# A change to a kernel

A Trainium2 kernel in raw Bass. Each change is traced through the code before it is run; then its result is given, and at the end why.

## The inputs

From the reference program:

~~~python
D_MODEL = 1024
BATCH = 1
SEQ = 512
DEPTH = 2
DEC_BATCH = 1
DEC_SEQ = 32
PAST_LEN = 128
CHUNK = 64
BAND_CHUNKS = 8
HEAD_DIM = 64
A_HEADS = 8
B_HEADS = 8
B_KEY_DIM = 64
B_VAL_DIM = 64
D_A = A_HEADS * HEAD_DIM
D_B = B_HEADS * B_KEY_DIM
AB_IN = 3 * D_A + 4 * D_B
REL_CLIP = 128
HGRN_BLOCK = 16
CONV_WIDTH = 3
N_GROUPS = 4
EXPERTS_PER_GROUP = 8
N_EXPERTS = N_GROUPS * EXPERTS_PER_GROUP
TOP_K_IN_GROUP = 2
D_EXPERT = 256
N_AB = (DEPTH + 1) // 2
N_C = DEPTH // 2
RMS_EPS = 1e-6
NEG_INF = -1e30
kernel_name = "chunk_band_hgrn2_shortconv_hmoe_step"
_drawn_inputs = setup_inputs
def setup_inputs(seed: int = 0) -> dict:
    key = jax.random.key(seed)
    ks = jax.random.split(key, 32)
    f32 = jnp.float32
    nrm = lambda k, shape, scale: jax.random.normal(k, shape, f32) * scale
    L_A = min(BAND_CHUNKS * CHUNK, PAST_LEN)
    return {
        "x_prompt": nrm(ks[0], (BATCH, SEQ, D_MODEL), 1.0),
        "x_sample": nrm(ks[1], (DEC_BATCH, DEC_SEQ, D_MODEL), 1.0),
        "cache_a_k": nrm(ks[2], (N_AB, DEC_BATCH, L_A, A_HEADS, HEAD_DIM), 1.0),
        "cache_a_v": nrm(ks[3], (N_AB, DEC_BATCH, L_A, A_HEADS, HEAD_DIM), 1.0),
        "state_hgrn": nrm(ks[4], (N_AB, DEC_BATCH, B_HEADS, B_KEY_DIM, B_VAL_DIM), 0.3),
        "state_conv": nrm(ks[5], (N_C, DEC_BATCH, CONV_WIDTH - 1, D_MODEL), 0.5),
        "norm_mix": 1.0 + nrm(ks[6], (DEPTH, D_MODEL), 0.01),
        "norm_ffn": 1.0 + nrm(ks[7], (DEPTH, D_MODEL), 0.01),
        "w_in_ab": nrm(ks[8], (N_AB, D_MODEL, AB_IN), D_MODEL ** -0.5),
        "w_out_ab": nrm(ks[9], (N_AB, D_A + D_B, D_MODEL), (D_A + D_B) ** -0.5),
        "q_norm": 1.0 + nrm(ks[10], (N_AB, HEAD_DIM), 0.01),
        "k_norm": 1.0 + nrm(ks[11], (N_AB, HEAD_DIM), 0.01),
        "rel_bias": nrm(ks[12], (N_AB, A_HEADS, 2 * REL_CLIP + 1), 0.1),
        "hgrn_lb_logits": nrm(ks[13], (N_AB + 1, D_B), 0.5),
        "hgrn_out_norm": 1.0 + nrm(ks[14], (N_AB, D_B), 0.01),
        "w_in_c": nrm(ks[15], (N_C, D_MODEL, 3 * D_MODEL), D_MODEL ** -0.5),
        "conv_w": nrm(ks[16], (N_C, CONV_WIDTH, D_MODEL), CONV_WIDTH ** -0.5),
        "w_out_c": nrm(ks[17], (N_C, D_MODEL, D_MODEL), D_MODEL ** -0.5),
        "w_group": nrm(ks[18], (DEPTH, D_MODEL, N_GROUPS), D_MODEL ** -0.5),
        "b_group": nrm(ks[19], (DEPTH, N_GROUPS), 0.01),
        "w_expert": nrm(ks[20], (DEPTH, D_MODEL, N_EXPERTS), D_MODEL ** -0.5),
        "b_expert": nrm(ks[21], (DEPTH, N_EXPERTS), 0.01),
        "w1": nrm(ks[22], (DEPTH, N_EXPERTS, D_MODEL, D_EXPERT), D_MODEL ** -0.5),
        "w3": nrm(ks[23], (DEPTH, N_EXPERTS, D_MODEL, D_EXPERT), D_MODEL ** -0.5),
        "w2": nrm(ks[24], (DEPTH, N_EXPERTS, D_EXPERT, D_MODEL), D_EXPERT ** -0.5),
    }
def setup_inputs(seed=0):
    import zlib
    import numpy as np
    out = dict(_drawn_inputs(seed))
    spreads = {}
    factors = {}
    for name, (base, spread) in spreads.items():
        noise = np.random.default_rng([zlib.crc32(name.encode()), seed]).standard_normal(out[name].shape)
        drawn = base * np.exp(spread * noise) if base else spread * noise
        out[name] = __import__('jax').numpy.asarray(drawn.astype(out[name].dtype))
    for name, factor in factors.items():
        out[name] = (out[name] * factor).astype(out[name].dtype)
    return out
~~~

## The kernel

This version passes the check below. Parts that the changes do not touch are left out, as marked.

~~~python
from contextlib import ExitStack
import numpy as np
import concourse.bass as bass
from concourse import mybir
F32 = mybir.dt.float32
F32R = mybir.dt.float32r
BF16 = mybir.dt.bfloat16
I32 = mybir.dt.int32
U32 = mybir.dt.uint32
ALU = mybir.AluOpType
ACT = mybir.ActivationFunctionType
AX = mybir.AxisListType
P = 128
D = 1024
KT = D // P
SEQ, DEC, PAST = 512, 32, 128
T = SEQ + DEC
NC = 5
ROWS = [128, 128, 128, 128, 32]
HALF = T // 2
NH, HD = 8, 64
DA = NH * HD
CH = 64
REL = 128
BLK = 16
PAIR = 2 * BLK
NPR = T // PAIR
EPS = 1e-6
NG, EPG = 4, 8
NE = NG * EPG
DE = 256
CAP = 64
ROUNDS = -(-T // CAP)
NR = NG + NE
CONV_BANKS = [6, 4, 0, 6, 4]
GROUPS = [4, 3, 5, 6, 0, 1, 2]
HG = DA // 2
UNITS = [NC, NC, 4, 4, 4, 4, 4, 4, NC, NC, NC, NC, NC, NC]
UNIT_END = [sum(UNITS[:n + 1]) for n in range(14)]
FIRST = [end - units for end, units in zip(UNIT_END, UNITS)]
SHARED = range(FIRST[6], FIRST[11])
UNIT_BANK = [u % 2 if u in SHARED else u % 4 for u in range(UNIT_END[-1])]
MASKED = -1e30
DROP = 35
LOW = 32
SLOTS = [[2, 3, 0, 1, 4, 5], [0, 1, 2, 3, 4, 5]]
OQ = 4
OW = D // OQ
def hmoe_step(nc, x_prompt, x_sample, cache_a_k, cache_a_v, state_hgrn, state_conv, norm_mix, norm_ffn,
# ... lines 50 to 53 left out
    KB = 1024
    BASE = 16512
    def at(name, kb, shape, dt=F32):
        return nc.alloc_sbuf_tensor_at(name, shape, dt, offset=BASE + int(kb * KB))
    def sem(name):
        return ctx.enter_context(nc.semaphore(name))
    with ctx:
        H = at("H", 0, [P, NC, D])
# ... lines 62 to 68 left out
        def small(name, n, dt=F32):
            nonlocal sm
            t = at(name, sm, [P, n], dt)
            sm += -(-n * 4 // 32) * 32 / KB
            return t
# ... lines 74 to 109 left out
        RING = 36
        w13 = [at(f"w13_{s}", RING + 24 * s, [P, 2, KT, DE]) for s in range(6)]
        w2s = [at(f"w2_{s}", RING + 24 * s + 16, [P, 2, D]) for s in range(6)]
        XN = at("XN", 132, [P, NC, D])
        XF = at("XF", 152, [P, NC, D])
        XT = [at(f"XT{l}", RING + 24 * SLOTS[l][3], [P, KT, T]) for l in range(2)]
        MISC = 169
# ... lines 117 to 121 left out
        HI = RING + 48
# ... lines 123 to 155 left out
        OUT_W = [[(152, 160), (RING + 32, RING + 40), (152, 160), (172, 180)],
# ... lines 157 to 165 left out
        MOE = 180
# ... lines 167 to 185 left out
        earlier = at("earlier", MOE + 4.625, [P, 2, NC, NE])
# ... lines 187 to 200 left out
        UW = 2 + SEQ + 2 + DEC
# ... lines 202 to 207 left out
        banks = ctx.enter_context(nc.psum_tensor("banks", [P, 8, 512], F32))
        bank = [banks[:, i, :] for i in range(8)]
        revs_dram = nc.dram_tensor("rev_bias_copies", [NH, 32, 640], F32, kind="Internal").ap()
        x_dram = [nc.dram_tensor(f"x_rows{i}", [T, D], F32, kind="Internal").ap() for i in range(2)]
        y_dram = [nc.dram_tensor(f"y_rows{i}", [2 * T * 2, 512], F32, kind="Internal").ap() for i in range(2)]
# ... lines 213 to 252 left out
        NXT = 2 * NC
        PAIRS = NE // 2
        def state_of(g):
            return g if g < NPR - 1 else NPR
        block = ctx.enter_context(nc.Block())
        def fetched(l, e):
            s = SLOTS[l][e % 6]
            return l * len([j for j in range(NE) if SLOTS[0][j % 6] == s]) + e // 6 + 1
        def out_arrived(l, q):
            return wo_in[(0, 1, 0, 2)[q]], 16 * ((2 * l + q // 2 + 1) if q % 2 == 0 else l + 1)
        def freed(unit, b):
            return len([u for u in range(unit + 1) if UNIT_BANK[u] == b])
        class Chain:
            def __init__(self, eng, done):
                self.eng, self.done, self.n = eng, done, 0
            def __call__(self, ins):
                self.n += 1
                ins.then_inc(self.done, 1)
                self.eng.wait_ge(self.done, self.n)
        def bc(ap, shape):
            return ap.to_broadcast(shape)
# ... lines 274 to 276 left out
            def x_load(c):
                src = x_prompt[0, c * P:(c + 1) * P, :] if c < 4 else x_sample[0, :, :]
                sp.dma_start(H[0:ROWS[c], c, :], src).then_inc(rows_in[c], 16)
            def group_load(n, parts=1):
                first = GROUPS[n // 2] * DA + (n % 2) * HG
                kt = KT // parts
                for i in range(parts):
                    sp.dma_start(wab[n % 3][:, i * kt:(i + 1) * kt, :],
                                 w_in_ab[0, i * kt * P:(i + 1) * kt * P, first:first + HG].rearrange("(k p) n -> p k n", p=P)).then_inc(half_in if i < parts - 1 else wab_in[n % 3], 16)
# ... lines 286 to 326 left out
            def out_load(l, q):
                w = (w_out_ab, w_out_c)[l]
                sp.dma_start(wo[l][q][:], w[0, :, q * OW:(q + 1) * OW].rearrange("(k p) n -> p k n", p=P)).then_inc(out_arrived(l, q)[0], 16)
# ... lines 330 to 332 left out
            def w13_load(l, e, s, done):
                for part, w in enumerate((w1, w3)):
                    sp.dma_start(w13[s][:, part, :, :], w[l, bass.ds(e, 1)].rearrange("e (p k) f -> p (e k) f", p=P)).then_inc(done, 16)
            def w2_load(l, e, s, done):
                sp.dma_start(w2s[s][:], w2[l, bass.ds(e, 1)].rearrange("e (a p) n -> p (e a) n", p=P)).then_inc(done, 16)
            def expert_load(l, e, part):
                s = SLOTS[l][e % 6]
                if part == 0:
                    w13_load(l, e, s, w13_in[s])
                else:
                    w2_load(l, e, s, w2_in[s])
            def first_load(l, j):
                for part in range(2):
                    expert_load(l, j, part)
            def router_load(l):
                sp.dma_start(wr[:, :, 0:NG], w_group[l].rearrange("(p k) n -> p k n", p=P)).then_inc(wr_in, 16)
                sp.dma_start(wr[:, :, NG:NR], w_expert[l].rearrange("(p k) n -> p k n", p=P)).then_inc(wr_in, 16)
                sp.dma_start(biasr[:, 0:NG], b_group[l:l + 1, :].partition_broadcast(P)).then_inc(wr_in, 16)
                sp.dma_start(biasr[:, NG:NR], b_expert[l:l + 1, :].partition_broadcast(P)).then_inc(wr_in, 16)
            wcv = w_in_c[0].rearrange("(k p) (a m n) -> a m p k n", p=P, a=3, n=P)
            def conv_load(m, s):
                for a in range(3):
                    sp.dma_start(wc[s][:, :, a, :], wcv[a, bass.ds(m, 1)].rearrange("m p k n -> p (m k) n")).then_inc(wc_in[s], 16)
# ... lines 356 to 448 left out
            def tri(t, view, pattern, base, mult, op, fill=0.0):
                tie(pool.affine_select(out=view, in_=view, compare_op=op, fill=fill, base=base, pattern=pattern,
                                       channel_multiplier=mult))
# ... lines 452 to 482 left out
            def split(raw, hi, lo):
                for r, x, y in zip(raw, hi, lo):
                    last = pool.tensor_copy(x, r)
                last.then_inc(w_hi, 1)
                pool.wait_ge(w_hi, split.n + 1)
                for r, x, y in zip(raw, hi, lo):
                    last = pool.tensor_tensor(y, r, x.bitcast(F32), ALU.subtract)
                last.then_inc(w_lo, 1)
                split.n += 1
# ... lines 492 to 502 left out
                def fetch(i, index, done):
                    pool.indirect_dma_start(xr[i][:, :], None, x_dram[l][:, :], bass.IndirectOffsetOnAxis(ap=index.bitcast(U32), axis=0),
                                            bounds_check=T - 1, oob_is_err=False).then_inc(done, 16)
                def scatter(i, index, done):
                    pool.indirect_dma_start(y_dram[l][:, :], bass.IndirectOffsetOnAxis(ap=index.bitcast(U32), axis=0),
                                            ys[i][:, :], None, bounds_check=4 * T - 1, oob_is_err=False).then_inc(done, 16)
# ... lines 509 to 539 left out
        def _(pe):
            def idle_products(b, count):
                for _ in range(count):
                    pe.matmul(bank[b][:, 0:P], ident[:], ident[:], start=True, stop=True)
            def norm_transpose(n, c):
                if n % 2 == 1 and c == 4:
                    idle_products(1, 6)
                pe.wait_ge(xn_ok, NC * n + c + 1)
                if n == 0 and c == 0:
                    pe.wait_ge(pool_c, zeroed[0])
                low = 6 if c % 2 == 0 else 4
                if n == 2:
                    low = CONV_BANKS[c]
                if n == 0 and c > 1:
                    pe.wait_ge(xt_d, NC * n + c - 1)
                if n == 2 and c > 2:
                    pe.wait_ge(xt_d, NC * n + c - 2)
                for half in range(2):
                    if n % 2 == 1 and c > 1:
                        pe.wait_ge(xt_a if half == 0 else xt_d, NC * n + c - 1)
                    for kk in range(4):
                        k = 4 * half + kk
                        last = pe.transpose(bank[low + half][:, kk * P:kk * P + ROWS[c]], (XN, XF)[n % 2][0:ROWS[c], c, k * P:(k + 1) * P],
                                            ident[0:ROWS[c], 0:ROWS[c]])
                    last.then_inc(xt_mm, 1)
            def norm_transposes(n):
                for c in range(NC):
                    norm_transpose(n, c)
# ... lines 568 to 583 left out
                def term(w, x, k, **flags):
                    if 2 <= n < 8:
                        return pe.matmul(out, w[:, k, cols], x[:, k, t], **flags)
                    return pe.matmul(out, x[:, k, t], w[:, k, :], **flags)
# ... lines 588 to 612 left out
            def rows_T(i):
                kind, c = divmod(i, NC)
                src = (q_tok, k_tok)[kind]
                pe.wait_ge(qk_ok, 2 * NC * kind + NC + c + 1)
                if i >= 2:
                    pe.wait_ge(qkT_ok, i - 1)
                else:
                    pe.wait_ge(zt_ok, NC)
                for m in range(4):
                    last = pe.transpose(bank[6 + i % 2][:, m * P:m * P + ROWS[c]], src[0:ROWS[c], c, m * P:(m + 1) * P],
                                        ident[0:ROWS[c], 0:ROWS[c]])
                last.then_inc(qkT_mm, 1)
            def hgrn_keys(c):
                if c == 0:
                    pe.wait_ge(hg_ok, 2)
                if c >= 2:
                    pe.wait_ge(ko_ok, c - 1)
                for m in range(4):
                    last = pe.transpose(bank[6 + c % 2][0:ROWS[c], m * P:(m + 1) * P], kinT[:, m, c * P:c * P + ROWS[c]], ident[:])
                last.then_inc(ko_mm, 1)
# ... lines 633 to 684 left out
            def hgrn_T(c):
                n = ROWS[c]
                pe.wait_ge(zt_ok, c + 1)
                pe.wait_ge(st_ok, min(c + 2, NC))
                for m in range(4):
                    last = pe.transpose(bank[2][:, m * P:m * P + n], ot[0:n, m * P:(m + 1) * P], ident[0:n, 0:n])
                last.then_inc(zt_mm, 1)
# ... lines 692 to 712 left out
            NP = NC * NH // 2
            def cached_T():
                pe.wait_ge(cache_in, 32)
                for m in range(4):
                    last = pe.transpose(bank[7][:, m * P:(m + 1) * P], kc[:, m * P:(m + 1) * P], ident[:])
                last.then_inc(kc_mm, 1)
# ... lines 719 to 723 left out
                else:
                    pe.wait_ge(qkT_ok, 2 * NC)
                    for b in range(4):
                        pe.wait_ge(z_free[b], freed(UNIT_END[-1] - 1, b))
                if c == 4:
                    pe.wait_ge(kc_ok, 1)
                heads = [slice(64 * par, 64 * par + 64) for par in range(2)]
                for par, head in enumerate(heads):
                    q = qT[head, c, m, 0:n]
                    if c < 4:
                        pe.matmul(bank[par][:, 0:P * (c + 1)], q, kT[head, m, 0:P * (c + 1)], start=True, stop=True).then_inc(s_mm, 1)
                    else:
                        pe.matmul(bank[par][0:DEC, 0:PAST], q, kcT[head, m, :], start=True, stop=True)
                        pe.matmul(bank[par][0:DEC, PAST:PAST + DEC], q, kT[head, m, SEQ:T], start=True, stop=True).then_inc(s_mm, 1)
            def keys(c):
                return [(P * j, P) for j in range(c + 1)] if c < 4 else [(0, PAST), (PAST, DEC)]
            def probs_T(j):
                c = j // 4
                n = ROWS[c]
                for par in range(2):
                    pe.wait_ge(p_ok, 2 * j + par + 1)
                    if j > 0:
                        pe.wait_ge(pT_a if par == 0 else pT_d, j)
                    for b, (k0, nk) in enumerate(keys(c)):
                        last = pe.transpose(bank[2 + par][0:nk, b * P:b * P + n], pr[par][0:n, k0:k0 + nk], ident[0:n, 0:n])
                    last.then_inc(pT_mm, 1)
            def values(j):
                c, m = divmod(j, 4)
                n = ROWS[c]
                pe.wait_ge(pT_a, j + 1)
                pe.wait_ge(pT_d, j + 1)
                if m == 0 and c == 1:
                    pe.wait_ge(zB_ok, NC)
                if m == 0 and c >= 2:
                    pe.wait_ge(zn_ok, c - 1)
                for b, (k0, nk) in enumerate(keys(c)):
                    v = va[:, b, :] if c < 4 else (vc[:, :], va[0:DEC, 4, :])[b]
                    for par in range(2):
                        h = 2 * m + par
                        last = pe.matmul(bank[4 + c % 2][64 * par:64 * par + 64, m * P:m * P + n], v[:, h * HD:(h + 1) * HD],
                                         prT[par][0:nk, b, 0:n], start=b == 0, stop=b == len(keys(c)) - 1)
                last.then_inc(pv_mm, 1)
            def sums_along(c):
                n = ROWS[c]
                pe.wait_ge(dg_ok, c + 1)
                if c > 0:
                    pe.wait_ge(rb_ok, c)
                for par in range(2):
                    last = pe.matmul(bank[6][64 * par:64 * par + 64, :].rearrange("p (m t) -> p m t", m=4)[:, :, 0:n],
                                     ones[0:n, 0:64], dg[0:n, par, :, 0:n], start=True, stop=True)
                last.then_inc(rb_mm, 1)
            for t in range(NP + 2):
                if t < NP:
                    scores(t)
                if 1 <= t <= NP:
                    probs_T(t - 1)
                if 2 <= t <= NP + 1:
                    values(t - 2)
                if t >= 5 and (t - 5) % 4 == 0:
                    sums_along((t - 5) // 4)
                if t == 8:
                    cached_T()
            def project_out(n, z, w, split_ok, splits):
                for i in range(OQ * NC):
                    s, c = divmod(i, NC)
                    if c == 0:
                        pe.wait_ge(split_ok, splits + s)
                    if i < NC:
                        z.arrived(c)
                    if i >= 4:
                        pe.wait_ge(op_add, OQ * NC * n + i - 3)
                    for k in range(KT):
                        for j, (a, b) in enumerate(((0, 0), (1, 0), (0, 1))):
                            last = pe.matmul(bank[i % 4][0:ROWS[c], 0:OW], z(a, k)[:, c * P:c * P + ROWS[c]], w(b, k, s),
                                             start=k == 0 and j == 0, stop=k == KT - 1 and j == 2)
                    last.then_inc(op_mm, 1)
                    if s == OQ - 1 and c >= 2:
                        norm_transpose(2 * n + 1, c - 2)
            def z_ab(part, k):
                return ((zA_hi, zA_lo), (zB_hi, zB_lo))[k // 4][part][:, k % 4, :]
            z_ab.arrived = lambda c: pe.wait_ge(zA_ok, c + 1)
            pe.wait_ge(z_lo, 1)
            project_out(0, z_ab, lambda part, k, s: (wo_hi, wo_lo)[part][0][s][:, k, :], w_lo, 15)
            def mixture(l):
                for c in (3, 4):
                    norm_transpose(2 * l + 1, c)
                pe.wait_ge(xt_a, NC * (2 * l + 2))
                pe.wait_ge(xt_d, NC * (2 * l + 2))
                pe.wait_ge(op_add, OQ * NC * (l + 1))
                pe.wait_ge(wr_in, 64 * (l + 1))
                for k in range(KT):
                    for p0, t in ((0, slice(0, 2 * P)), (64, slice(2 * P, T))):
                        last = pe.matmul(bank[0][p0:p0 + NR, 0:t.stop - t.start], wr[:, k, :], XT[l][:, k, t], start=k == 0, stop=k == KT - 1)
                last.then_inc(lg_mm, 1)
                pe.wait_ge(lgT_ok, 2 * l + 2)
                for c in range(NC):
                    p0, t0 = (0, c * P) if c < 2 else (64, (c - 2) * P)
                    last = pe.transpose(bank[2 + p0 // 64][0:ROWS[c], c * NR:(c + 1) * NR], lgT[p0:p0 + NR, t0:t0 + ROWS[c]], ident[p0:p0 + NR, p0:p0 + NR])
                last.then_inc(lg_mm, 1)
                idle_products(4, 26)
                pe.wait_ge(msk_ok, l + 1)
                mask = maskb[:].rearrange("p c n -> p (c n)")
                pe.matmul(bank[1][:, 0:NC * NE], upper_b[:], mask, start=True, stop=False)
                for j in range(1, NC):
                    last = pe.matmul(bank[1][:, j * NE:NC * NE], ones_b[:], mask[:, 0:(NC - j) * NE], start=False, stop=j == NC - 1)
                last.then_inc(rk_mm, 1)
                def tables(i):
                    if i == 0:
                        pe.matmul(bank[2][:, 0:4 * NE], base_l[:], base_r[:], start=True, stop=False)
                    for c in range(NC):
                        last = pe.matmul(bank[2][:, 0:4 * NE], hot_slot[:, NC * i + c, :], row_of[:, i, c, :],
                                         start=False, stop=i == 1 and c == NC - 1)
                    return last
                idle_products(4, 11)
                pe.wait_ge(sel_ok, 2 * l + 1)
                tables(0)
                pe.wait_ge(sel_ok, 2 * l + 2)
                tables(1).then_inc(tb_mm, 1)
                def gathered_T(i, done):
                    for half in range(2):
                        for kk in range(4):
                            k = 4 * half + kk
                            last = pe.transpose(bank[half][:, kk * P:(kk + 1) * P], xr[i][:, k * P:(k + 1) * P], ident[:])
                        last.then_inc(done, 1)
                def hidden(s, i, ab, hb, done):
                    for k in range(KT):
                        for f in range(2):
                            last = pe.matmul(bank[hb][64 * f:64 * f + 64, 0:2 * P].rearrange("p (w j) -> p w j", w=2),
                                             xgT[i][:, k, 64 * ab:64 * ab + 64],
                                             w13[s][:, :, k, f * P:(f + 1) * P], start=k == 0, stop=k == KT - 1)
                    last.then_inc(done, 1)
                def hidden_T(ab, done):
                    pe.transpose(bank[5][:, ab * P:(ab + 1) * P], hh[ab][:], ident[:]).then_inc(done, 1)
                def rows_out(s, ab, done):
                    for f in range(2):
                        for n in range(2):
                            last = pe.matmul(bank[6 + ab][64 * n:64 * n + 64, :], hT[ab][:, 64 * f:64 * f + 64],
                                             w2s[s][:, f, n * 512:(n + 1) * 512], start=f == 0, stop=f == 1)
                    last.then_inc(done, 1)
                E = l * NE
                G = l * PAIRS
                idle_products(4, 22)
                pe.wait_ge(xr_in[0], 16 * (PAIRS // 2 * l + 1))
                gathered_T(0, g_mm)
                pe.wait_ge(rk_ok, l + 1)
                pe.matmul(bank[2][0:1, P:2 * P], c1[7][:, 0:1], ident[:], start=True, stop=True).then_inc(cm_mm, 1)
                for u_ in range(PAIRS):
                    i = u_ % 2
                    pair = [2 * u_, 2 * u_ + 1]
                    pe.wait_ge(xg_a, G + u_ + 1)
                    pe.wait_ge(xg_d, G + u_ + 1)
                    for ab, e in enumerate(pair):
                        pe.wait_ge(w13_in[SLOTS[l][e % 6]], 32 * fetched(l, e))
                        pe.wait_ge(hh_ok, E + e + 1)
                        hidden(SLOTS[l][e % 6], i, ab, 3 + ab, h_mm)
                    pe.wait_ge(hh_ok, E + 2 * u_ + 3)
                    hidden_T(0, t_mm)
                    if u_ + 1 < PAIRS:
                        pe.wait_ge(xr_in[1 - i], 16 * (PAIRS // 2 * l + (u_ + 1) // 2 + 1))
                        gathered_T(1 - i, g_mm)
                    pe.wait_ge(hh_ok, E + 2 * u_ + 4)
                    pe.wait_ge(ht_ok, E + 2 * u_ + 1)
                    hidden_T(1, t_mm)
                    for ab, e in enumerate(pair):
                        pe.wait_ge(ht_ok, E + e + 1)
                        pe.wait_ge(w2_in[SLOTS[l][e % 6]], 16 * fetched(l, e))
                        pe.wait_ge(ys_ok, E + e + 1)
                        rows_out(SLOTS[l][e % 6], ab, y_mm)
                pe.wait_ge(cnt_ok, l + 1)
                pe.wait_ge(ys_ok, NE * (l + 1) + 2)
                most = pe.value_load(cnt_i[0:1, l:l + 1], min_val=0, max_val=T)
                o = ov[l]
                with pe.If(most > CAP), pe.Fori(0, ROUNDS - 1) as r:
                    with pe.If(most > CAP * r + CAP):
                        pe.wait_ge(o["sel"], r * (NE + 2) + 2)
                        for i in range(2):
                            last = tables(i)
                        last.then_inc(o["mm"], 1)
                        with pe.Fori(0, NE) as e:
                            n = r * NE + e
                            pe.wait_ge(o["xr"], n * 16 + 16)
                            gathered_T(1, o["mm"])
                            pe.wait_ge(o["hid"], r * (3 * NE + 1) + e * 3 + 2)
                            pe.wait_ge(o["w"], n * 48 + 48)
                            hidden(3, 0, 0, 3, o["mm"])
                            pe.wait_ge(o["hid"], r * (3 * NE + 1) + e * 3 + 3)
                            hidden_T(0, o["mm"])
                            pe.wait_ge(o["hid"], r * (3 * NE + 1) + e * 3 + 4)
                            rows_out(3, 0, o["mm"])
            mixture(0)
            def conv_terms(s, half, a):
                for k in range(KT):
                    for j, (w, x) in enumerate(((wc_hi, xc_hi), (wc_hi, xc_lo), (wc_lo, xc_hi))):
                        last = pe.matmul(bank[3 * half + a][:, 0:HALF], w[s][:, k, a, :], x[:, k, half * HALF:(half + 1) * HALF],
                                         start=k == 0 and j == 0, stop=k == KT - 1 and j == 2)
                if a == 2:
                    last.then_inc(c_mm, 1)
            def frames_ready(c):
                pe.wait_ge(xt_a, NC * 2 + c)
                pe.wait_ge(xt_d, NC * 2 + c)
            for c in range(3):
                norm_transpose(2, c)
            pe.wait_ge(wc_lo_ok, 1)
            frames_ready(3)
            for a in range(3):
                if a == 2:
                    norm_transpose(2, 3)
                    norm_transpose(2, 4)
                conv_terms(0, 0, a)
            frames_ready(NC)
            for a in range(3):
                conv_terms(0, 1, a)
            for m in range(1, KT):
                pe.wait_ge(wc_lo_ok, m + 1)
                for half in range(2):
                    pe.wait_ge(cg_ok, 2 * m + half + 1)
                    for a in range(3):
                        conv_terms(m % 2, half, a)
            def z_c(part, k):
                return g_lo[:, k, :] if part == 1 else g_hi[k // 4][:, k % 4, :]
            z_c.arrived = lambda c: pe.wait_ge(z_lo, 1 + 2 * (KT - 1) + (1 if c < 2 else 2))
            project_out(1, z_c, lambda part, k, s: (wo_hi, wo_lo)[part][1][s][:, k, :], w_lo, 15 + OQ)
            mixture(1)
        @block.scalar
        def _(act):
            act.nop().then_inc(ys_ok, 2)
            def square(n, c):
                if n == 0:
                    act.wait_ge(rows_in[c], 16)
                    if c == NC - 1:
                        act.wait_ge(const_ok, 1)
                else:
                    act.wait_ge(h_ok, NC * (n - 1) + c + 1)
                act.activation(junk[:], H[:, c, :], ACT.Square, accum_out=ssq[:, c:c + 1]).then_inc(sq_done, 1)
                act.wait_ge(sq_done, NC * n + c + 1)
                act.activation(rms[:, c:c + 1], ssq[:, c:c + 1], ACT.Sqrt, bias=epsc[:, 0:1], scale=1.0 / D).then_inc(rt_ok, 1)
            def squares(n):
                for c in range(NC):
                    square(n, c)
            def xt_copy(n, c, half, done):
                act.wait_ge(xt_mm, NXT * n + 2 * c + half + 1)
                act.activation(XT[n // 2][:, 4 * half:4 * half + 4, c * P:c * P + ROWS[c]],
                               bank[6 - 2 * (c % 2) + half][:, :].rearrange("p (k t) -> p k t", k=4)[:, :, 0:ROWS[c]], ACT.Copy).then_inc(done, 1)
            def group_hi(n):
                if n < 14:
                    act.wait_ge(wab_in[n % 3], 16 * (n // 3 + 1))
                    act.activation(wab_hi[n % 3][:], wab[n % 3][:], ACT.Copy).then_inc(w_hi, 1)
            def first_hi(half):
                k = slice(half * KT // 2, (half + 1) * KT // 2)
                act.wait_ge((half_in, wab_in[0])[half], 16)
                return act.activation(wab_hi[0][:, k, :], wab[0][:, k, :], ACT.Copy)
            def mixer_in_hi(n, chunks=range(NC)):
                for c in chunks:
                    low = 6 - 2 * (c % 2) if n == 0 else CONV_BANKS[c]
                    for half in range(2):
                        act.wait_ge(xt_mm, NXT * n + 2 * c + half + 1)
                        last = act.activation(xc_hi[:, 4 * half:4 * half + 4, c * P:c * P + ROWS[c]],
                                              bank[low + half][:, :].rearrange("p (k t) -> p k t", k=4)[:, :, 0:ROWS[c]], ACT.Copy)
                    last.then_inc(xt_a, 1)
            act.wait_ge(pool_c, zeroed[0])
            act.activation(warm[:], epsc[:], ACT.Sqrt)
            square(0, 0)
            first_hi(0)
            mixer_in_hi(0, [0])
            first_hi(1).then_inc(w_hi, 1)
            square(0, 1)
            for c in range(2, NC):
                square(0, c)
                mixer_in_hi(0, [c - 1])
                if c == 3:
                    group_hi(1)
            mixer_in_hi(0, [NC - 1])
            group_hi(2)
            group_hi(3)
            act.wait_ge(lbm_ok, 1)
            act.activation(lbe[:], lbe[:], ACT.Exp).then_inc(lbe_ok, 1)
            def hgrn_key_rows(c):
                n = ROWS[c]
                act.wait_ge(ko_mm, c + 1)
                act.activation(kr[c][0:n, :], bank[6 + c % 2][0:n, :], ACT.Copy).then_inc(ko_ok, 1)
            def hgrn_square(c):
                n = ROWS[c]
                act.wait_ge(o_mm, c + 1)
                if c > 0:
                    act.wait_ge(hms_ok, c)
                act.activation(osq[0:n, :].rearrange("p (q n) -> p q n", q=2), banks[0:n, 6:8, 0:256], ACT.Square).then_inc(osq_ok, 1)
            def hgrn_root(c):
                n = ROWS[c]
                act.wait_ge(hms_ok, c + 1)
                if c > 0:
                    act.wait_ge(zt_ok, c)
                act.activation(oms[0:n, :], oss[0:n, :], ACT.Sqrt, bias=epsc[0:n, 0:1], scale=1.0 / HD).then_inc(orms_ok, 1)
            for n in range(6):
                if n > 0:
                    group_hi(n + 3)
                if n == 2:
                    act.wait_ge(f_ok, 5)
                    act.activation(fT[:], fT[:], ACT.Ln).then_inc(ln_ok, 1)
                if n == 3:
                    act.wait_ge(cum_ok, 6)
                    act.activation(fT[:], cumT[:], ACT.Exp).then_inc(exp_ok, 1)
                    act.activation(cumT[:], cumT[:], ACT.Exp, scale=-1.0).then_inc(exp_ok, 1)
                    act.activation(dec[:], dec[:], ACT.Exp).then_inc(exp_ok, 1)
                dst, fn = ((fT, ACT.Sigmoid), (qdecT, ACT.Silu), (gateT, ACT.Silu))[n // 2]
                for b in range(4):
                    un = FIRST[n + 2] + b
                    m, half = 2 * (n % 2) + b // 2, b % 2
                    act.wait_ge(z_mm, un + 1)
                    act.activation(dst[:, m, half * HALF:(half + 1) * HALF], bank[UNIT_BANK[un]][:, 0:HALF], fn).then_inc(z_free[UNIT_BANK[un]], 1)
                    if 1 <= un - SHARED.start <= NC:
                        hgrn_key_rows(un - SHARED.start - 1)
            for i in range(4 * NC):
                un = 34 + i
                n = ROWS[i % NC]
                if i % NC == 0:
                    group_hi(9 + i // NC)
                act.wait_ge(z_mm, un + 1)
                if i >= 4:
                    act.wait_ge(qms_ok, i - 3)
                b, c = UNIT_BANK[un], i % NC
                sl, heads = 4 * (i % 4), NH // 2
                if i == 2 * NC:
                    act.wait_ge(rb_dma, 32)
                    act.wait_ge(o_mm, 3)
                for h in range(heads):
                    last = act.activation(qsq[i % 2][0:n, h * HD:(h + 1) * HD], bank[b][0:n, h * HD:(h + 1) * HD], ACT.Square,
                                          accum_out=hss[0:n, sl + h:sl + h + 1])
                last.then_inc(qsq_ok, 1)
                lo = (i // NC % 2) * HG
                act.activation((q_tok if i < 2 * NC else k_tok)[0:n, c, lo:lo + HG], bank[b][0:n, 0:HG], ACT.Copy).then_inc(z_free[b], 1)
                act.wait_ge(qsq_ok, i + 1)
                act.activation(hms[0:n, sl:sl + heads], hss[0:n, sl:sl + heads], ACT.Sqrt, bias=epsc[0:n, 0:1], scale=1.0 / HD).then_inc(qrt_ok, 1)
                if i // 3 < NC and i % 3 == 0:
                    hgrn_square(i // 3)
                if i // 3 < NC and i % 3 == 1:
                    hgrn_root(i // 3)
            for i in range(2 * NC):
                un, (hh_, c) = 54 + i, divmod(i, NC)
                if c == 0:
                    group_hi(13 + hh_)
                act.wait_ge(z_mm, un + 1)
                act.activation(va[0:ROWS[c], c, hh_ * HG:(hh_ + 1) * HG], bank[UNIT_BANK[un]][0:ROWS[c], 0:HG], ACT.Copy).then_inc(z_free[UNIT_BANK[un]], 1)
                act.wait_ge(z_free[UNIT_BANK[un]], freed(un, UNIT_BANK[un]))
                act.nop().then_inc(v_ok, 1)
            NP = NC * NH // 2
            def soft(i):
                c, n = i // NH, ROWS[i // NH]
                w = P * (c + 1) if c < 4 else PAST + DEC
                act.wait_ge(s_ok, i + 1)
                if i >= 2:
                    act.wait_ge(pT_mm, i - 1)
                act.activation(pr[i % 2][0:n, 0:w], sneg[i % 2][0:n, 0:w], ACT.Exp, bias=nmaxs[0:n, i:i + 1], scale=-1.0,
                               accum_out=rsum[0:n, i:i + 1]).then_inc(p_ok, 1)
            def prob_copy(j):
                c = j // 4
                act.wait_ge(pT_mm, 2 * j + 1)
                if j > 0:
                    act.wait_ge(pv_mm, j)
                if c < 4:
                    act.activation(prT[0][:, 0:c + 1, :], bank[2][:, 0:P * (c + 1)].rearrange("p (k t) -> p k t", t=P), ACT.Copy).then_inc(pT_a, 1)
                else:
                    tie(act.activation(prT[0][:, 0, 0:DEC], bank[2][:, 0:DEC], ACT.Copy))
                    act.activation(prT[0][0:DEC, 1, 0:DEC], bank[2][0:DEC, P:P + DEC], ACT.Copy).then_inc(pT_a, 1)
            tie = Chain(act, ach)
            for t in range(NP + 4):
                if t >= 6 and (t - 6) % 4 == 0:
                    c = (t - 6) // 4
                    act.wait_ge(rb_mm, c + 1)
                    if c > 0:
                        act.wait_ge(zn_ok, c)
                    act.activation(rb[:, :, 0:ROWS[c]], bank[6][:, :].rearrange("p (m t) -> p m t", m=4)[:, :, 0:ROWS[c]],
                                   ACT.Copy).then_inc(rb_ok, 1)
                if t >= 7 and (t - 7) % 4 == 0:
                    c = (t - 7) // 4
                    act.wait_ge(zn_ok, c + 1)
                    act.activation(zA_hi[:, :, c * P:c * P + ROWS[c]], zA[:, :, 0:ROWS[c]], ACT.Copy).then_inc(zAh_ok, 1)
                if t < NP:
                    soft(2 * t)
                if 1 <= t <= NP:
                    prob_copy(t - 1)
                if t < NP:
                    soft(2 * t + 1)
                if t == 1:
                    act.wait_ge(zB_ok, NC)
                    act.activation(zB_hi[:], zB[:], ACT.Copy).then_inc(z_hi, 1)
                if t == 9:
                    act.wait_ge(kc_mm, 1)
                    act.activation(kcT[:], bank[7][:, :].rearrange("p (m t) -> p m t", m=4), ACT.Copy).then_inc(kc_ok, 1)
            def out_hi(l, q):
                act.wait_ge(*out_arrived(l, q))
                act.activation(wo_hi[l][q][:], wo[l][q][:], ACT.Copy).then_inc(w_hi, 1)
            def mixture(l):
                if l == 0:
                    act.wait_ge(w_lo, 15)
                for q in range(1, OQ):
                    out_hi(l, q)
                for c in range(NC):
                    square(2 * l + 1, c)
                    if c >= 2:
                        xt_copy(2 * l + 1, c - 2, 0, xt_a)
                        xt_copy(2 * l + 1, c - 2, 1, xt_d)
                xt_copy(2 * l + 1, 3, 0, xt_a)
                xt_copy(2 * l + 1, 3, 1, xt_d)
# ... lines 1127 to 1133 left out
                E = l * NE
                def xg_low(i):
                    return act.activation(xgT[i][:, 0:4, :].rearrange("p k s -> p (k s)"), bank[0][:, :], ACT.Copy)
# ... lines 1137 to 1163 left out
            def conv_hi(m):
                act.wait_ge(wc_in[m % 2], 48 * (m // 2 + 1))
                act.activation(wc_hi[m % 2][:], wc[m % 2][:], ACT.Copy).then_inc(wc_hi_ok, 1)
            def conv_out_hi(q):
                out_hi(1, q)
# ... lines 1169 to 1188 left out
        def _(dve):
# ... lines 1190 to 1192 left out
            def by_rows(ap):
                return ap.rearrange("p (q k) -> p q k", k=KT)
            def norm(n, c):
                gain = gmix if n % 2 == 0 else gffn
                dve.wait_ge(rt_ok, NC * n + c + 1)
                tie(dve.reciprocal(rstd[:, c:c + 1], rms[:, c:c + 1]))
                if c == 0:
                    dve.wait_ge(gmix_in if n % 2 == 0 else gffn_in, 16 * (n // 2 + 1 + n % 2))
                x, h, g = (XN, XF)[n % 2][:, c, :], H[:, c, :], gain[:]
                if n % 2 == 1:
                    x, h, g = x.rearrange("p (k q) -> p q k", k=KT), by_rows(h), by_rows(g)
                dve.scalar_tensor_tensor(x, h, rstd[:, c:c + 1], g, ALU.mult, ALU.mult).then_inc(xn_ok, 1)
            def xt_high(n, c):
                dve.wait_ge(xt_mm, NXT * n + 2 * c + 2)
                dve.tensor_copy(XT[n // 2][:, 4:8, c * P:c * P + ROWS[c]],
                                bank[7 - 2 * (c % 2)][:, :].rearrange("p (k t) -> p k t", k=4)[:, :, 0:ROWS[c]]).then_inc(xt_d, 1)
            def mixer_in_lo(n, lo, chunks=range(NC)):
                for c in chunks:
                    low, t = 6 - 2 * (c % 2) if n == 0 else CONV_BANKS[c], slice(c * P, c * P + ROWS[c])
                    dve.wait_ge(xt_a, NC * n + c + 1)
                    for half in range(2):
                        last = dve.tensor_tensor(lo[:, 4 * half:4 * half + 4, t],
                                                 bank[low + half][:, :].rearrange("p (k t) -> p k t", k=4)[:, :, 0:ROWS[c]],
                                                 xc_hi[:, 4 * half:4 * half + 4, t].bitcast(F32), ALU.subtract)
                    last.then_inc(xt_d, 1)
            def vb_copy(hh_, c):
                un = FIRST[hh_] + c
                dve.wait_ge(z_mm, un + 1)
                dve.tensor_copy(vb[0:ROWS[c], c, hh_ * HG:(hh_ + 1) * HG], bank[un % 4][0:ROWS[c], 0:HG]).then_inc(z_free[un % 4], 1)
# ... lines 1222 to 1282 left out
            def hgrn_mask(c):
                n = ROWS[c]
                dve.wait_ge(a_mm, c + 1)
                for par in range(2):
                    last = dve.copy_predicated(am[c][0:n, par, :, :],
                                               bc(tri_mask[0:n, :].bitcast(U32).unsqueeze(1), [n, 4, PAIR]),
                                               bank[2 + 2 * (c % 2) + par][0:n, 0:4 * PAIR].rearrange("p (m t) -> p m t", m=4))
                last.then_inc(a_ok, 1)
            def hgrn_sums(c):
                n = ROWS[c]
                dve.wait_ge(osq_ok, c + 1)
                dve.tensor_reduce(oss[0:n, :], osq[0:n, :].rearrange("p (h v) -> p h v", h=NH), AX.X, ALU.add).then_inc(hms_ok, 1)
            def hgrn_norm(c):
                n = ROWS[c]
                dve.wait_ge(orms_ok, c + 1)
                tie(dve.reciprocal(ors[0:n, :], oms[0:n, :]))
                if c > 0:
                    dve.wait_ge(zt_mm, c)
                dve.tensor_tensor(ot[0:n, :].rearrange("p (m q v) -> p q m v", m=4, q=2),
                                  banks[0:n, 6:8, 0:256].rearrange("p q (m v) -> p q m v", m=4),
                                  bc(ors[0:n, :].rearrange("p (q m) -> p q m", q=2).unsqueeze(3), [n, 2, 4, HD]), ALU.mult).then_inc(zt_ok, 1)
            def hgrn_gate(c):
                n = ROWS[c]
                t = slice(c * P, c * P + n)
                dve.wait_ge(zt_mm, c + 1)
                dve.tensor_tensor(zB[:, :, t], bank[2].rearrange("p (m t) -> p m t", m=4)[:, :, 0:n],
                                  gateT[:, :, t], ALU.mult).then_inc(zB_ok, 1)
# ... lines 1310 to 1367 left out
            def rows_T(i):
                kind, c = divmod(i, NC)
                src = bank[6 + i % 2][:, :].rearrange("p (m t) -> p m t", m=4)[:, :, 0:ROWS[c]]
                dst = kT[:, :, c * P:c * P + ROWS[c]] if kind else qT[:, c, :, 0:ROWS[c]]
                dve.wait_ge(qkT_mm, i + 1)
                if kind:
                    dve.tensor_copy(dst, src).then_inc(qkT_ok, 1)
                else:
                    dve.tensor_scalar(dst, src, qgain[:, 0:1], None, ALU.mult).then_inc(qkT_ok, 1)
# ... lines 1377 to 1380 left out
            NP = NC * NH // 2
            def score_max(i):
                c, h = divmod(i, NH)
                n = ROWS[c]
                w, b0 = (P * (c + 1), 384 - P * c) if c < 4 else (PAST + DEC, 256)
                dve.wait_ge(s_mm, i + 1)
                if i >= 2:
                    dve.wait_ge(p_ok, i - 1)
                dve.tensor_tensor_reduce(out=sneg[i % 2][0:n, 0:w], in0=bank[i % 2][0:n, 0:w], in1=bias[0:n, h, b0:b0 + w],
                                         scale=-1.0, scalar=-MASKED, op0=ALU.add, op1=ALU.min,
                                         accum_out=nmaxs[0:n, i:i + 1]).then_inc(s_ok, 1)
            def prob_copy(j):
                c = j // 4
                dve.wait_ge(pT_mm, 2 * j + 2)
                if j > 0:
                    dve.wait_ge(pv_mm, j)
                if c < 4:
                    dve.tensor_copy(prT[1][:, 0:c + 1, :], bank[3][:, 0:P * (c + 1)].rearrange("p (k t) -> p k t", t=P)).then_inc(pT_d, 1)
                else:
                    tie(dve.tensor_copy(prT[1][:, 0, 0:DEC], bank[3][:, 0:DEC]))
                    dve.tensor_copy(prT[1][0:DEC, 1, 0:DEC], bank[3][0:DEC, P:P + DEC]).then_inc(pT_d, 1)
            def sums_diagonal(c):
                n = ROWS[c]
                sl = slice((c % 2) * NH, (c % 2 + 1) * NH)
                dve.wait_ge(p_ok, NH * (c + 1))
                tie(dve.reciprocal(rinv[0:n, sl], rsum[0:n, c * NH:(c + 1) * NH]))
                if c > 0:
                    dve.wait_ge(rb_mm, c)
                dve.tensor_tensor(dg[0:n, :, :, 0:n], bc(ident[0:n, 0:n].unsqueeze(1).unsqueeze(1), [n, 2, 4, n]),
                                  bc(rinv[0:n, sl].rearrange("p (m q) -> p q m", q=2).unsqueeze(3), [n, 2, 4, n]), ALU.mult).then_inc(dg_ok, 1)
            def heads_norm(c):
                n = ROWS[c]
                dve.wait_ge(pv_mm, 4 * (c + 1))
                dve.wait_ge(rb_ok, c + 1)
                dve.tensor_tensor(zA[:, :, 0:n], bank[4 + c % 2][:, :].rearrange("p (m t) -> p m t", m=4)[:, :, 0:n],
                                  rb[:, :, 0:n], ALU.mult).then_inc(zn_ok, 1)
            def heads_lo(c):
                n = ROWS[c]
                dve.wait_ge(zAh_ok, c + 1)
                dve.tensor_tensor(zA_lo[:, :, c * P:c * P + n], zA[:, :, 0:n],
                                  zA_hi[:, :, c * P:c * P + n].bitcast(F32), ALU.subtract).then_inc(zA_ok, 1)
# ... lines 1422 to 1437 left out
            def out_lo(l, q):
                dve.wait_ge(w_hi, 15 + OQ * l + q)
                dve.tensor_tensor(wo_lo[l][q][:], wo[l][q][:], wo_hi[l][q][:].bitcast(F32), ALU.subtract).then_inc(w_lo, 1)
# ... lines 1441 to 1469 left out
                def first_max(v, w, rev, eq, key, hot, top):
                    tie(dve.tensor_reduce(top, v, AX.X, ALU.max))
                    tie(dve.tensor_tensor(eq, v, bc(top.unsqueeze(2), [P, NC, w]), ALU.is_equal))
                    tie(dve.tensor_tensor(key, eq, bc(rev.unsqueeze(1), [P, NC, w]), ALU.mult))
                    tie(dve.tensor_reduce(c1[1][:], key, AX.X, ALU.max))
                    tie(dve.tensor_tensor(hot, key, bc(c1[1][:].unsqueeze(2), [P, NC, w]), ALU.is_equal))
# ... lines 1476 to 1523 left out
            def hot_slots(i):
                full = [P, NC, 2 * CAP]
                return dve.tensor_tensor(hot_slot[:, NC * i:NC * i + NC, :], bc(rank[:, NC * i:NC * i + NC].unsqueeze(2), full),
                                         bc(slot_no[:].unsqueeze(1), full), ALU.is_equal)
            def row_numbers():
                return dve.scalar_tensor_tensor(yidx[:], found[:, 0:NE], 2.0 * LOW, found[:, 3 * NE:4 * NE], ALU.mult, ALU.add)
            def mixture(l):
                route(l)
                E = l * NE
                def xg_high(i, b=1):
                    return dve.tensor_copy(xgT[i][:, 4 * b:4 * b + 4, :].rearrange("p k s -> p (k s)"), bank[b][:, :])
# ... lines 1535 to 1594 left out
            def combine(l, c):
                n = ROWS[c]
                dve.wait_ge(rows_in[c], 16 + 32 * (l + 1))
                h = H[0:n, c, :]
                for i in range(2):
                    tie(dve.scalar_tensor_tensor(h, yab[c][0:n, i, :], gate[i][0:n, c:c + 1], h, ALU.mult, ALU.add))
                dve.nop().then_inc(h_ok, 1)
            def conv_lo(m):
                s = m % 2
                dve.wait_ge(wc_hi_ok, m + 1)
                dve.tensor_tensor(wc_lo[s][:], wc[s][:], wc_hi[s][:].bitcast(F32), ALU.subtract).then_inc(wc_lo_ok, 1)
            def conv_out_lo(q):
                out_lo(1, q)
            def conv_g_lo(m, half):
                t = slice(half * HALF, (half + 1) * HALF)
                dve.wait_ge(z_hi, 1 + 2 * m + half + 1)
                tie(dve.tensor_tensor(g_lo[:, m, t], gst[:, half, :], g_hi[m // 4][:, m % 4, t].bitcast(F32), ALU.subtract))
                dve.nop().then_inc(z_lo, 1)
# ... lines 1613 to 1640 left out
_INS = ['x_prompt', 'x_sample', 'cache_a_k', 'cache_a_v', 'state_hgrn', 'state_conv', 'norm_mix', 'norm_ffn', 'w_in_ab',
        'w_out_ab', 'q_norm', 'k_norm', 'rel_bias', 'hgrn_lb_logits', 'hgrn_out_norm', 'w_in_c', 'conv_w', 'w_out_c',
        'w_group', 'b_group', 'w_expert', 'b_expert', 'w1', 'w3', 'w2']
_OUTS = [(1, SEQ, D), (1, DEC, D), (1, 1, SEQ, NH, HD), (1, 1, SEQ, NH, HD), (1, 1, PAST, NH, HD), (1, 1, PAST, NH, HD),
         (1, 1, NH, HD, HD), (1, 1, NH, HD, HD), (1, 1, 2, D), (1, 1, 2, D)]
def kernel(**inputs):
# ... lines 1647 to 1652 left out
    for name in _INS:
        a = _np.ascontiguousarray(inputs[name])
        arrays[f"in_{name}_dram"] = a
        args.append(nc.dram_tensor(f"in_{name}_dram", a.shape, _mybir.dt.from_np(a.dtype), kind="ExternalInput").ap())
    for i, shape in enumerate(_OUTS):
        args.append(nc.dram_tensor(f"out_{i}_dram", shape, _mybir.dt.float32, kind="ExternalOutput").ap())
# ... lines 1659 to 1662 left out
~~~

## The check

Each version is built for the chip and then run in the instruction-level simulator with its race detector on. The run must end, and the outputs must be finite and agree with the reference within bounds. A version can fail by a data race, a semaphore race, a deadlock, NaN or inf, wrong values, a read of memory that it has not written, or a refusal by the build. The simulator fills memory that was never written with NaN and refuses most reads of bytes that still belong to an earlier tile. The race detector takes semaphore waits and drains, with what follows from them, as order. Queue order serves between TensorE's matmuls and transposes, except in the row-tile case below; on another engine it does not order a compute instruction's write after an earlier compute instruction's read, whatever the distance. It also counts as data races, when nothing orders them, two engines on one PSUM bank and 32-partition quadrant, reads included; two matmuls from different row tiles of one tiling mode into one bank and quadrant; and two Pool instructions in which different Q7 cores both read or both write the same 16 partitions, the cores being counted from each operand's start partition. A wait on an engine's compute instruction covers its earlier compute instructions. Most reads of SBUF or PSUM bytes last written under another tensor's name are refused, padding included.

## Change 1, to the kernel above

~~~diff
--- before.py
+++ after.py
@@ -921,8 +921,10 @@
             def frames_ready(c):
                 pe.wait_ge(xt_a, NC * 2 + c)
                 pe.wait_ge(xt_d, NC * 2 + c)
+            idle_products(2, 140)
             for c in range(3):
                 norm_transpose(2, c)
+                idle_products(2, (10, 4, 12)[c])
             pe.wait_ge(wc_lo_ok, 1)
             frames_ready(3)
             for a in range(3):
~~~

### Trace

1. The diff has two hunks of code, both in the PE program after `mixture(0)`.
   - `idle_products(2, 140)` before `for c in range(3)`: 140 matmuls into `bank[2][:, 0:P]`, reading `ident`.
   - `idle_products(2, (10, 4, 12)[c])` inside that loop: 10, 4 and 12 more into the same columns. No semaphore, tag or shape is altered.

2. Legality. The helper issues `pe.matmul(bank[b][:, 0:P], ident[:], ident[:], start=True, stop=True)`. The operands are the 128 x 128 `ident` in SBUF. The output is 128 fp32 columns, 512 bytes of a 2 KiB bank. The same helper runs in `mixture` on bank 4 and in `norm_transpose` on bank 1. The tuple is indexed by c = 0, 1, 2, which is within its three entries. `ident` was read by PE in every earlier transpose, so it is written under that name; `norm_transpose(2, c)` reads it right after, so its bytes are still needed and live.

3. Who last used bank 2 before the 140? In `mixture(0)`, PE writes it three times: the logit transposes (`bank[2 + p0 // 64]`, p0 = 0), `tables(0)` and `tables(1)`, and the count transpose `pe.matmul(bank[2][0:1, P:2 * P], c1[7][:, 0:1], ident[:], ...).then_inc(cm_mm, 1)`. The readers sit in left-out lines of `mixture` and `route`. Could one of them still be reading when the idle matmuls begin?

4. Readers of the tables. After `tb_mm`, their product gives the gather indices; PE waits `xr_in[0] >= 16` (l = 0), and 16 pairs of gathers follow. PE then waits `rk_ok >= 1` before its count product writes quadrant 0 of bank 2. A late reader of all the tables' partitions would already meet that write. The exact copy line is left out; the printed dependence is index, fetch, `xr_in`, PE.

5. Reader of the count. PE executes `pe.wait_ge(cnt_ok, l + 1)` and then `value_load(cnt_i[0:1, l:l + 1])`. The value in `cnt_i` derives from the bank 2 row, so the row's read precedes the increment, unless the hidden line signals oddly. It also waits `ys_ok >= 34`, which frees banks 6 and 7. Both waits come before the idle matmuls in the PE stream, so the count row is closed.

6. Overflow rounds, if `most > CAP`. Each round calls `tables(i)` into bank 2 and signals `o["mm"]`, and then each of 32 experts waits `o["xr"] >= n*16 + 16`: 16 for n = 0, 512 for n = 31. Those fetches need indices taken from bank 2 after the tables, so the last round's read is also behind a wait of PE. If the branch is skipped, nothing new is written there.

7. Concurrent use by other engines while the idle products run. `norm_transpose(2, c)` uses `CONV_BANKS` = 6, 4, 0, hence pairs 6/7, 4/5, 0/1. ACT's `mixer_in_hi` and DVE's `mixer_in_lo` for n = 2 read `bank[low + half]`, the same pairs. Bank 2 is in none of them. `combine` on DVE works on `H` and `yab`, both SBUF. `conv_hi` and `conv_lo` are SBUF to SBUF. So no PSUM pairing with PE on bank 2.

8. Later use of bank 2. `conv_terms(s, half, a)` writes `bank[3 * half + a]`; bank 2 is half 0, a = 2. On the first trip, a = 0 and 1 fill banks 0 and 1, `norm_transpose(2, 3)` and `(2, 4)` fill 6/7 and 4/5, and only then a = 2 begins with `start=True`. Does an idle value leak in? The Trainium skill's page on PSUM says a first matmul clears the written-bits over the bank and quadrants and overwrites, so columns 0:272 hold only the convolution's sums. The last 12 idle products precede all of it in the PE stream, and the page on TensorE states that matmuls start and complete in program order.

9. Row tiles: the idle products have K = 128 and M = 128, as do the conv matmuls. The K = 36 transposes in bank 2 are from another tiling mode and lie far back, with waits between. No accumulation group is open in bank 2, since the last matmul of `tables(1)` has `stop=True` and the count product was started and stopped.

10. Waits: `xt_mm` counts stay at two per chunk because only transposes increment it. `xn_ok`, `wc_lo_ok` and `c_mm` are untouched, and the idle products wait on nothing, so they add delay and no cycle.

11. Weighing: the riskiest new access is the first idle write to bank 2 against the count row's reader, closed by `pe.wait_ge(cnt_ok, l + 1)`. The remaining doubt is an unseen late reader in the mixture. The forecast is a pass.

Verdict before the run: it passes the check (chance of passing: 92 in 100).

### Result

The version passed the check. It also gave the right result on a Trainium2 chip.

## Why change 1 passed

A near version failed with a data race:

~~~text
PsumBankConflict: PSUM bank conflict (core 0): Activation READ(banks) and the earlier PE WRITE(banks) both use PSUM bank 1, partitions 0-31, and nothing orders them: the earlier instruction is PE instruction #4066 and engine Activation is only synchronized with PE instructions through #4056.
Prior Instruction I-6400 :  PE Matmult out=[dt.float32@banks_set+512:[[4096, 128], [1, 128]]] in=[dt.float32@ident_50_set:[[128, 128], [1, 128]], dt.float32@ident_50_set:[[128, 128], [1, 128]]] start_tensor_calc=True stop_tensor_calc=True tile_size=(128, 128) tile_position=(0, 0) 
[cut]
~~~

From that version to this one:

~~~diff
--- before.py
+++ after.py
@@ -922,8 +922,8 @@
                 pe.wait_ge(xt_a, NC * 2 + c)
                 pe.wait_ge(xt_d, NC * 2 + c)
-            idle_products(1, 140)
+            idle_products(2, 140)
             for c in range(3):
                 norm_transpose(2, c)
-                idle_products(1, (10, 4, 12)[c])
+                idle_products(2, (10, 4, 12)[c])
             pe.wait_ge(wc_lo_ok, 1)
             frames_ready(3)
~~~

The change survives because its idle products go to bank 2, which no engine reads while the frames of n = 2 are moved. `CONV_BANKS = [6, 4, 0, 6, 4]` with `bank[low + half]` gives the pairs 6/7, 4/5 and 0/1.

The near version used `idle_products(1, ...)`, and bank 1 is the second half of chunk 2's frame. Its message names an Activation read of bank 1 against an earlier PE matmul with `ident` as both operands and 128 columns, so an idle product. The Activation side is likely `mixer_in_hi` at c = 2, half = 1. That copy waits `xt_mm` for 10 * 2 + 2 * 2 + 1 + 1 = 26, met by the last transpose; the 12 idle products after it increment nothing. The write is #4066 and Activation is ordered only through #4056. If #4056 is that transpose, #4066 is the tenth of the twelve.

The deciding rule, in the PSUM skill page and the message, is that two engines on one bank and quadrant need an order. Bank 2 is next written in the same queue by `conv_terms(0, 0, 2)` with `start=`, after the idle products. Before them, `pe.wait_ge(cnt_ok, l + 1)` precedes the new writes.

The trace in hindsight. The forecast was right. Step 7 decided it: it lists the pairs 6/7, 4/5 and 0/1 and notes that bank 2 is in none of them, which is exactly what the near version got wrong. Step 8 closes the later use of bank 2, with 272 columns and a = 2 after the last transposes. Step 1 is false in "two hunks": the diff has one hunk holding two added lines. Step 4 is false in "16 pairs of gathers follow": PE waits for one gather for each of the 16 pairs of experts, so there are 16 gathers in all and 15 follow the first.

Steps 3 to 6 rest partly on left-out readers in `mixture` and `route`. The simulator's pass settles the doubt about a late reader of bank 2 for that run's schedule. Step 11 ranks the count row as the riskiest access, while the near version shows the Activation read of the frames as the demonstrated danger; step 7 had covered that.

To carry over. When idle matmuls are added between transposes, list every bank that other engines still read at that point, both halves of each pair included, because a semaphore on the last transpose does not cover the idle writes issued after it.
